# A change to a kernel

A Trainium2 kernel in raw Bass. Each change is traced through the code before it is run; then its result is given, and at the end why.

## The inputs

From the reference program:

~~~python
D_MODEL = 1024
BATCH = 1
SEQ = 256
DEPTH = 2
HEAD_DIM = 64
MOBA_HEADS = 8
DSA_HEADS = 8
MOBA_BLOCK = 256
MOBA_TOPK = 3
MOBA_QCHUNK = 32
DSA_TOPK = 256
DSA_QBLOCK = 128
IDX_HEADS = 4
IDX_DIM = 64
REL_BUCKETS = 32
REL_MAX_DIST = 1024
MLA_HEADS = 16
MLA_Q_RANK = 384
MLA_KV_RANK = 256
MLA_NOPE = 64
MLA_ROPE = 32
MLA_V = 64
MLA_QK = MLA_NOPE + MLA_ROPE
MLA_QBLOCK = 128
ROPE_BASE = 10000.0
D_FF_DENSE = 2816
N_EXPERTS = 8
TOP_K = 2
D_FF_EXPERT = 3584
EPS = 1e-6
EVEN_IN_SIZES = [MOBA_HEADS * HEAD_DIM] * 3 + [DSA_HEADS * HEAD_DIM] * 3 + [IDX_HEADS * IDX_DIM, IDX_DIM, IDX_HEADS]
D_IN_EVEN = sum(EVEN_IN_SIZES)
ODD_IN_SIZES = [MLA_Q_RANK, MLA_KV_RANK, MLA_ROPE]
D_IN_ODD = sum(ODD_IN_SIZES)
kernel_name = "hybrid_moba_dsa_mla_moe"
_drawn_inputs = setup_inputs
def setup_inputs(seed: int = 0) -> dict:
    key = jax.random.key(seed)
    ks = iter(jax.random.split(key, 40))
    f32 = jnp.float32
    def w(shape, fan_in):
        return jax.random.normal(next(ks), shape, f32) * (fan_in ** -0.5)
    def gain(shape):
        return 1.0 + 0.1 * jax.random.normal(next(ks), shape, f32)
    NE = (DEPTH + 1) // 2
    NO = DEPTH // 2
    return {
        "x": jax.random.normal(next(ks), (BATCH, SEQ, D_MODEL), f32),
        "rel_bias": 0.5 * jax.random.normal(next(ks), (REL_BUCKETS, MOBA_HEADS + DSA_HEADS), f32),
        "mix_norm_e": gain((NE, D_MODEL)),
        "w_in_e": w((NE, D_MODEL, D_IN_EVEN), D_MODEL),
        "moba_q_norm": gain((NE, HEAD_DIM)),
        "moba_k_norm": gain((NE, HEAD_DIM)),
        "dsa_q_norm": gain((NE, HEAD_DIM)),
        "dsa_k_norm": gain((NE, HEAD_DIM)),
        "w_out_e": w((NE, (MOBA_HEADS + DSA_HEADS) * HEAD_DIM, D_MODEL), (MOBA_HEADS + DSA_HEADS) * HEAD_DIM),
        "ffn_norm_e": gain((NE, D_MODEL)),
        "w_gate_e": w((NE, D_MODEL, D_FF_DENSE), D_MODEL),
        "w_up_e": w((NE, D_MODEL, D_FF_DENSE), D_MODEL),
        "w_down_e": w((NE, D_FF_DENSE, D_MODEL), D_FF_DENSE),
        "mix_norm_o": gain((NO, D_MODEL)),
        "w_in_o": w((NO, D_MODEL, D_IN_ODD), D_MODEL),
        "q_a_norm": gain((NO, MLA_Q_RANK)),
        "kv_a_norm": gain((NO, MLA_KV_RANK)),
        "w_uq": w((NO, MLA_Q_RANK, MLA_HEADS * MLA_QK), MLA_Q_RANK),
        "w_ukv": w((NO, MLA_KV_RANK, MLA_HEADS * (MLA_NOPE + MLA_V)), MLA_KV_RANK),
        "mla_q_norm": gain((NO, MLA_QK)),
        "mla_k_norm": gain((NO, MLA_QK)),
        "w_out_o": w((NO, MLA_HEADS * MLA_V, D_MODEL), MLA_HEADS * MLA_V),
        "ffn_norm_o": gain((NO, D_MODEL)),
        "w_router": w((NO, D_MODEL, N_EXPERTS), D_MODEL),
        "b_router": 0.01 * jax.random.normal(next(ks), (NO, N_EXPERTS), f32),
        "w_gate_o": w((NO, N_EXPERTS, D_MODEL, D_FF_EXPERT), D_MODEL),
        "w_up_o": w((NO, N_EXPERTS, D_MODEL, D_FF_EXPERT), D_MODEL),
        "w_down_o": w((NO, N_EXPERTS, D_FF_EXPERT, D_MODEL), D_FF_EXPERT),
    }
def setup_inputs(seed=0):
    import zlib
    import numpy as np
    out = dict(_drawn_inputs(seed))
    spreads = {}
    factors = {}
    for name, (base, spread) in spreads.items():
        noise = np.random.default_rng([zlib.crc32(name.encode()), seed]).standard_normal(out[name].shape)
        drawn = base * np.exp(spread * noise) if base else spread * noise
        out[name] = __import__('jax').numpy.asarray(drawn.astype(out[name].dtype))
    for name, factor in factors.items():
        out[name] = (out[name] * factor).astype(out[name].dtype)
    return out
~~~

## The kernel

This version passes the check below. Parts that the changes do not touch are left out, as marked.

~~~python
import concourse.bass as bass
from concourse import mybir
from contextlib import ExitStack
P = 128
S = 256
TT = S // P
D = 1024
DC = D // P
HD = 64
NH = 16
IDXH = 4
BUCKETS = 32
FFD = 2816
QR, KVR, ROPE = 384, 256, 32
QKD = 96
NE = 8
FFE = 3584
DSA_KEEP = 64
EPS = 1e-6
MASKED = -1e30
TAKEN = -3e38
K_ID, K_IOTA, K_TRI, K_ONES = 0, 128, 256, 384
# ... lines 23 to 25 left out
K_ALL = 1024
LOG = 384
RAW = 7
STG = 3
CW = 2048
NT = 512
G_MIX_E, G_FFN_E, G_MIX_O, G_FFN_O, G_QA, G_KVA, G_HEAD, G_MLA, G_ROWS = 0, 8, 16, 24, 32, 35, 37, 41, 43
IDXW = IDXH * HD + HD + IDXH
FF_TILES = -(-FFD // NT)
# ... lines 35 to 37 left out
GROUPS = 4
GH = NH // GROUPS
def hybrid_trunk(nc, x, rel_bias, mix_norm_e, w_in_e, moba_q_norm, moba_k_norm, dsa_q_norm,
# ... lines 41 to 52 left out
    IN_TILES = [(6 * NT, IDXW)] + [(n * NT, NT) for n in range(6)]
    IN_TURN = [0, 1, 2, None, 3, 4, None]
    C_IN = plan([rows(w_in_e, kh * 512, 4, c, n) for c, n in IN_TILES for kh in range(2)])
    C_OUTE = plan([rows(w_out_e, kh * 512, 4, n * NT, NT) for n in range(2) for kh in range(2)])
    FF_W = [min(NT, FFD - j * NT) for j in range(FF_TILES)]
    C_FF = plan([rows(w, kh * 512, 4, j * NT, FF_W[j]) for j in range(FF_TILES)
                 for w in (w_gate_e, w_up_e) for kh in range(2)])
    C_FD = plan([rows(w_down_e, q * 256, 2, 0, D) for q in range(FFD // 256)])
    LAT = [(0, QR), (QR, KVR + ROPE)]
    C_LAT = plan([rows(w_in_o, kh * 512, 4, c, n) for c, n in LAT for kh in range(2)])
    C_HEADS = plan([a for g in range(GROUPS) for a in
                    (rows(w_uq, 0, 3, g * GH * QKD, GH * QKD), rows(w_ukv, 0, 2, g * GH * P, GH * P))])
    C_OUTO = plan([rows(w_out_o, kh * 512, 4, n * NT, NT) for n in range(2) for kh in range(2)])
    C_ROUTE = plan([rows(w_router, 0, DC, 0, NE)])
    C_MOE = len(chunks)
    with ExitStack() as ctx:
        sems = {}
        def sem(name):
            if name not in sems:
                sems[name] = ctx.enter_context(nc.semaphore(name))
            return sems[name]
        def sb(name, shape, dt=f32):
            return ctx.enter_context(nc.sbuf_tensor(name, shape, dt))
        raw = sb("raw", [P, RAW, CW])
        w_hi = sb("w_hi", [P, STG, CW], f32r)
        w_lo = sb("w_lo", [P, STG, CW], f32r)
        X = sb("X", [P, TT, D])
        a_hi = sb("a_hi", [P, DC, S], f32r)
        a_lo = sb("a_lo", [P, DC, S], f32r)
        cst = sb("cst", [P, K_ALL])
# ... lines 83 to 88 stand in the diff
        pos = sb("pos", [P, TT, 2 * NE])
        comb = sb("comb", [P, TT, NE])
        need = sb("need", [1, NE], i32)
        ident = cst[:, K_ID:K_ID + P]
        iota = cst[:, K_IOTA:K_IOTA + P]
        mask = cst[:, K_MASK:K_MASK + LOG]
        arena_words = 18976
        arena = sb("arena", [P, arena_words])
        base = nc.sbuf_base - 4 * arena_words
        def place(at, name, shape, dt=f32):
            n = 1
            for v in shape[1:]:
                n *= v
            assert at + n <= arena_words, (name, at + n)
            return nc.alloc_sbuf_tensor_at(name, shape, dt, offset=base + 4 * at), at + n
        xn, z = place(0, "xn", [P, TT, D])
# ... lines 105 to 123 left out
        act_hi, z = place(z0, "act_hi", [P, FFD // P, S], f32r)
        act_lo, z = place(z, "act_lo", [P, FFD // P, S], f32r)
# ... lines 126 to 128 left out
        latn, z = place(z0, "latn", [P, TT, QR + KVR])
        rot, _ = place(z0, "rot", [P, 2, TT * GH * ROPE])
        lat_hi, z = place(z, "lat_hi", [P, 5, S], f32r)
# ... lines 132 to 134 left out
        lat_lo, z = place(z, "lat_lo", [P, 5, S], f32r)
        kpe, z = place(z, "kpe", [P, TT, ROPE])
        qkT, z = place(z, "qkT", [P, NH, 2 * S])
        kpj, _ = place(z, "kpj", [P, TT * ROPE])
        qk, z = place(z, "qk", [P, 2, 2 * TT * GH, QKD])
        sq1, z = place(z, "sq1", [P, TT * (QR + KVR)])
        gbc, z = place(z, "gbc", [P, 2, ROPE])
        rtab, z = place(z, "rtab", [P, 2, 2, TT, ROPE])
        h_hi, z = place(z0, "h_hi", [P, TT, D], f32r)
        h_lo, z = place(z, "h_lo", [P, TT, D], f32r)
        zr = z
        ffg, _ = place(zr, "ffg", [P, D])
# ... lines 147 to 156 left out
        PS = ctx.enter_context(nc.psum_tensor("PS", [P, 8, NT], f32))
        bias_dram = nc.dram_tensor("bias_scratch", [16, LOG], f32)
        raw_full = [sem(f"raw_full{i}") for i in range(RAW)]
        hi_done, lo_done, mm_done = sem("hi_done"), sem("lo_done"), sem("mm_done")
# ... lines 161 to 166 left out
            sp.dma_start(X[:, :, :], x[0].rearrange("(t p) d -> p t d", p=P)).then_inc(sem("x_in"), 16)
            sp.dma_start(cst[:, :], consts).then_inc(sem("x_in"), 16)
# ... lines 169 to 204 left out
        def _(act):
# ... lines 206 to 215 left out
            def split(c):
# ... lines 217 to 219 left out
                if c >= STG:
                    act.wait_ge(mm_done, c - STG + 1)
                n = chunks[c].shape[1] * chunks[c].shape[2]
                nc.scalar.activation(w_hi[:, c % STG, 0:n], raw[:, c % RAW, 0:n], ACT.Copy).then_inc(hi_done, 1)
            def split_to(c):
# ... lines 225 to 241 stand in the diff
                        nc.scalar.activation(a_hi[:, 2 * c:2 * c + 2, :],
                                             PS[:, 4 + c, :].rearrange("p (d t) -> p d t", d=2), ACT.Copy)\
                            .then_inc(sem("norm_hi"), 2)
                        continue
                    for d in range(2):
# ... lines 247 to 252 stand in the diff
                        h = h0 + s - 3
                        act.wait_ge(sem("at_tr"), h + 1)
                        if h >= 2:
                            act.wait_ge(sem("at_pv"), h - 1)
                        nc.scalar.activation(probs_t[:, h % 2, :], PS[:, 6 + h % 2, 0:LOG], ACT.Copy)\
                            .then_inc(sem("at_pt"), 1)
                    if s < n:
                        h = h0 + s
                        act.wait_ge(sem("at_max"), h + 1)
                        nc.scalar.activation(logits[:, h % 4, 0:P], logits[:, h % 4, 0:P], ACT.Exp,
                                             bias=nm[:, h, 0:1], accum_out=rs[:, h, 0:1]).then_inc(sem("at_exp"), 1)
                        nc.scalar.activation(logits[:, h % 4, P:LOG], logits[:, h % 4, P:LOG], ACT.Exp,
                                             bias=nm[:, h, 1:2], accum_out=rs[:, h, 1:2]).then_inc(sem("at_exp"), 1)
                    if s >= 4 and (h0 + s - 4) % 2:
                        h = h0 + s - 4
# ... lines 268 to 276 stand in the diff
                    bank = 4 + 2 * (m % 2) + half
                    src = PS[:, bank, :].rearrange("p (d t) -> p d t", d=2)
                    if m == 0:
                        if half == 0:
# ... lines 281 to 289 left out
            for n in range(7):
                split_to(min(C_IN + 2 * n + 4, C_OUTE + 1))
                m = IN_TURN[n]
                if m:
# ... lines 294 to 299 left out
                    nc.scalar.activation(st[:, 64:80], st[:, 48:64], ACT.Sqrt).then_inc(sem("qk_rt"), 1)
                if n >= 1 and IN_TURN[n - 1] is not None:
                    qk_evac(IN_TURN[n - 1])
                if n == 2:
                    for h in range(IDXH):
                        act.wait_ge(sem("idx_mm"), h + 1)
                        if h >= 2:
                            act.wait_ge(sem("idx_acc"), 2 * (h - 1))
# ... lines 308 to 315 stand in the diff
                    act.wait_ge(sem("ff_tr"), k + 1)
                    nc.scalar.activation(act_hi[:, 2 * k:2 * k + 2, :],
                                         PS[:, 4 + k % 4, :].rearrange("p (d t) -> p d t", d=2), ACT.Copy)\
                        .then_inc(sem("ff_hi"), 1)
            for k in range(4 * FF_TILES + 4):
                split_to(max(nsplit[0], C_FF + k + 1))
                if k % 4 == 3 and k // 4 < FF_TILES:
                    j = k // 4
                    w = FF_W[j]
                    act.wait_ge(mm_done, C_FF + 4 * j + 2)
                    if j >= 1:
                        act.wait_ge(sem("up_read"), j)
# ... lines 328 to 352 stand in the diff
                    for s, col in enumerate((G_ROWS + 4, G_MLA + 1)):
                        nc.scalar.activation(qkT[0:QKD, h, s * S:(s + 1) * S], PS[0:QKD, 6 + h % 2, s * S:(s + 1) * S],
                                             ACT.Copy, scale=gain[0:QKD, col:col + 1]).then_inc(sem("grp_ev"), 1)
            for g in range(GROUPS):
                qb, kb = 2 * (2 * g % 3), 2 * ((2 * g + 1) % 3)
                kv = PS[:, kb:kb + 2, :].rearrange("p t (h n) -> p t h n", h=GH)
                act.wait_ge(mm_done, C_HEADS + 2 * g + 1)
                if g >= 1:
                    act.wait_ge(sem("grp_sqread"), 2 * g)
                nc.scalar.activation(sq1[:, 0:TT * QR].rearrange("p (t n) -> p t n", t=TT),
                                     PS[:, qb:qb + 2, 0:GH * QKD], ACT.Square).then_inc(sem("grp_sq"), 1)
# ... lines 364 to 395 left out
            def result(i):
                act.wait_ge(mm_done, C_MOE + (i + 1) * EXPERT_CHUNKS)
                nc.scalar.activation(y_hi[:, :].rearrange("p (a n) -> p a n", a=2), PS[:, 2:4, :], ACT.Copy,
                                     scale=st[:, 90:91]).then_inc(sem("moe_yhi"), 1)
# ... lines 400 to 443 left out
        def _(dve):
            steps = [0]
            def step(ins):
                steps[0] += 1
                ins.then_inc(sem("dve_step"), 1)
                dve.wait_ge(sem("dve_step"), steps[0])
            nsplit = [0]
            def split(c):
# ... lines 452 to 455 left out
                nc.vector.tensor_tensor(w_lo[:, c % STG, 0:n], raw[:, c % RAW, 0:n], w_hi[:, c % STG, 0:n],
                                        ALU.subtract).then_inc(lo_done, 1)
            def split_to(c):
# ... lines 459 to 482 stand in the diff
                        nc.vector.tensor_tensor(a_lo[:, 2 * c:2 * c + 2, :],
                                                PS[:, 4 + c, :].rearrange("p (d t) -> p d t", d=2),
                                                a_hi[:, 2 * c:2 * c + 2, :], ALU.subtract).then_inc(sem("norm_lo"), 2)
                        continue
                    for d in range(2):
                        dc = 2 * c + d
                        nc.vector.scalar_tensor_tensor(out=a_lo[:, dc, :], in0=PS[:, 4 + c, d * S:(d + 1) * S],
# ... lines 490 to 495 stand in the diff
                        h = h0 + s
# ... lines 497 to 499 left out
                        bank = PS[:, 4 + h % 2, :]
                        if bias:
                            nc.vector.tensor_tensor(logits[:, h % 4, 0:P], bank[:, 0:P], brev[:, h, 0:P][:, ::-1], ALU.add)
                            nc.vector.tensor_tensor(logits[:, h % 4, P:LOG], bank[:, P:LOG], brev[:, h, :][:, ::-1],
                                                    ALU.add).then_inc(sem("at_add"), 1)
# ... lines 505 to 514 left out
                    if 1 <= s <= n:
                        h = h0 + s - 1
                        dve.wait_ge(sem("at_exp"), 2 * h + 2)
                        nc.vector.reciprocal(rs[:, h, 2:4], rs[:, h, 0:2]).then_inc(sem("at_rcp"), 1)
                    if s >= 5 and (h0 + s - 5) % 2:
                        h = h0 + s - 5
                        dve.wait_ge(sem("at_ohi"), h // 2 + 1)
                        nc.vector.tensor_tensor(a_lo[:, h // 2 % 8, :], PS[:, h // 2 % 2, 0:S], a_hi[:, h // 2 % 8, :],
                                                ALU.subtract).then_inc(sem("at_olo"), 1)
# ... lines 524 to 526 left out
            nc.vector.tensor_copy(gain[:, 0:G_ROWS], PS[:, 0, 0:G_ROWS]).then_inc(sem("gain_copy"), 1)
            dve.wait_ge(sem("gain_copy"), 1)
            nc.vector.tensor_scalar(gain[:, G_ROWS:G_ROWS + 4], gain[:, G_HEAD:G_HEAD + 4], HD ** -0.5, None, ALU.mult)\
                .then_inc(sem("gain_set"), 1)
# ... lines 531 to 538 stand in the diff
                    step(nc.vector.max(top8[:, 8:16], score[:, P:LOG]))
                    nc.vector.match_replace(score[:, 0:P], top8[:, 0:8], score[:, 0:P], TAKEN)
                    step(nc.vector.match_replace(score[:, P:LOG], top8[:, 8:16], score[:, P:LOG], TAKEN))
            for n in range(7):
                split_to(min(C_IN + 2 * n + 4, C_OUTE + 1))
                dve.wait_ge(mm_done, C_IN + 2 * n + 2)
# ... lines 545 to 570 left out
                if n == 2:
                    for h in range(IDXH):
                        dve.wait_ge(sem("idx_relu"), h + 1)
                        for t, (a, b) in enumerate(((0, P), (P, LOG))):
                            if h:
                                dve.wait_ge(sem("idx_acc"), 2 * h - 1 + t)
                            nc.vector.scalar_tensor_tensor(out=score[:, a:b], in0=relu[:, h % 2, a:b],
                                                           scalar=st[:, 16 + 4 * t + h:17 + 4 * t + h],
                                                           in1=(score[:, a:b] if h else cst[:, K_MASK + a:K_MASK + b]),
                                                           op0=ALU.mult, op1=ALU.add).then_inc(sem("idx_acc"), 1)
                    dve.wait_ge(sem("idx_acc"), 2 * IDXH)
                if 3 <= n <= 6:
                    top_rounds(2 * (n - 3), 2 * (n - 2))
            step(nc.vector.tensor_scalar(dmask[:, :], score[:, :], TAKEN / 2, MASKED, ALU.is_gt, ALU.mult))
# ... lines 585 to 599 stand in the diff
                    dve.wait_ge(sem("ff_hi"), k + 1)
                    nc.vector.tensor_tensor(act_lo[:, 2 * k:2 * k + 2, :],
                                            PS[:, 4 + k % 4, :].rearrange("p (d t) -> p d t", d=2),
                                            act_hi[:, 2 * k:2 * k + 2, :], ALU.subtract).then_inc(sem("ff_lo"), 1)
            for k in range(4 * FF_TILES + 4):
                split_to(max(nsplit[0], C_FF + k + 1))
                if k % 4 == 1 and k >= 5:
# ... lines 607 to 609 left out
                    dve.wait_ge(mm_done, C_FF + 4 * j + 4)
                    if j >= 2:
                        dve.wait_ge(sem("ff_tr"), FB0[j - 1])
                    nc.vector.tensor_tensor(hn[:, j % 2, :, 0:w], PS[:, 2:4, 0:w], sg[:, :, 0:w], ALU.mult)\
# ... lines 614 to 645 stand in the diff
                    tab = cst[:, at:at + TT * 16].rearrange("p (t n) -> p t n", t=TT)
                    ins = nc.vector.tensor_tensor(rtab[:, s, b, :, :].rearrange("p t (a n) -> p t a n", a=2),
                                                  gbc[:, s, :].rearrange("p (a n) -> p a n", a=2).unsqueeze(1).to_broadcast([P, TT, 2, 16]),
                                                  tab.unsqueeze(2).to_broadcast([P, TT, 2, 16]), ALU.mult)
# ... lines 650 to 656 left out
            for g in range(GROUPS):
# ... lines 658 to 684 left out
                nc.vector.tensor_tensor(k4[:, :, :, 0:64], kv[:, :, :, 0:64],
                                        rk.unsqueeze(3).to_broadcast([P, TT, GH, 64]), ALU.mult).then_inc(sem("item_read"), 1)
# ... lines 687 to 692 left out
                for b in range(2):
                    ins = nc.vector.tensor_tensor(r2[b], xq, rtab[:, 0, b, :, :].unsqueeze(2).to_broadcast([P, TT, GH, ROPE]),
                                                  ALU.mult)
                step(ins)
                nc.vector.tensor_tensor(xq[:, :, :, 0:16], r2[0][:, :, :, 0:16], r2[1][:, :, :, 16:32], ALU.subtract)
                nc.vector.tensor_tensor(xq[:, :, :, 16:32], r2[0][:, :, :, 16:32], r2[1][:, :, :, 0:16], ALU.add)\
# ... lines 699 to 708 stand in the diff
            dve.wait_ge(mm_done, C_ROUTE + 1)
            R = lambda k: rt[:, k, 0:TT * NE].rearrange("p (t e) -> p t e", t=TT)
# ... lines 711 to 759 left out
            def result(i):
# ... lines 761 to 832 left out
        def _(pool):
            def heads(h0, n, logits):
                for h in range(h0, h0 + n):
                    pool.wait_ge(sem("at_rcp"), h + 1)
                    nc.gpsimd.tensor_scalar(logits[:, h % 4, 0:P], logits[:, h % 4, 0:P], rs[:, h, 2:3], None, ALU.mult)
                    nc.gpsimd.tensor_scalar(logits[:, h % 4, P:LOG], logits[:, h % 4, P:LOG], rs[:, h, 3:4], None,
                                            ALU.mult).then_inc(sem("at_norm"), 1)
# ... lines 840 to 845 left out
            with nc.allow_non_contiguous_dma(reason="a window of the table for each partition"):
                pool.dma_start(brev[:, :, :], bass.AP(bias_dram, 0, [[1, P], [LOG, NH], [1, S]]))\
# ... lines 848 to 858 stand in the diff
            def product(dst, xh, xl, wh, wl, first, last):
                nc.tensor.matmul(dst, xh, wh, start=first, stop=False)
                nc.tensor.matmul(dst, xh, wl, start=False, stop=False)
                return nc.tensor.matmul(dst, xl, wh, start=False, stop=last)
            def chunk(c, kn, n, body):
                pe.wait_ge(lo_done, c + 1)
# ... lines 865 to 890 stand in the diff
                        h = h0 + s
                        if h >= 2:
                            pe.wait_ge(sem("at_add"), h - 1)
                        bank = PS[:, 4 + h % 2, :]
                        nc.tensor.matmul(bank[:, 0:P], q_of(h, 0), k_of(h)[:, 0:P], start=True, stop=True)
                        nc.tensor.matmul(bank[:, P:LOG], q_of(h, 1), k_of(h), start=True, stop=True).then_inc(sem("at_qk"), 1)
# ... lines 897 to 914 left out
            pe.wait_ge(sem("x_in"), 32)
# ... lines 916 to 922 left out
            def turn_heads(m):
# ... lines 924 to 927 left out
                for half in range(2):
                    bank = 4 + 2 * (m % 2) + half
# ... lines 930 to 939 left out
            for n in range(7):
                if n >= 2:
                    pe.wait_ge(sem("tile_read"), n - 1)
# ... lines 943 to 949 stand in the diff
                    pe.wait_ge(sem("qk_evac"), 2)
# ... lines 951 to 968 left out
            def turn_ff(j):
                pe.wait_ge(sem("up_read"), j + 1)
                for k in range(FB0[j], FB0[j + 1]):
                    if k >= 4:
                        pe.wait_ge(sem("ff_lo"), k - 3)
                    for d in range(2):
                        for t in range(TT):
                            f = (2 * (k - FB0[j]) + d) * P
                            ins = nc.tensor.transpose(PS[:, 4 + k % 4, d * S + t * P:d * S + (t + 1) * P],
                                                      hn[:, j % 2, t, f:f + P], ident)
                    ins.then_inc(sem("ff_tr"), 1)
# ... lines 980 to 986 stand in the diff
            pe.wait_ge(sem("gate_read"), FF_TILES)
            pe.wait_ge(sem("up_read"), FF_TILES)
# ... lines 989 to 1017 stand in the diff
                    if h >= 2:
                        pe.wait_ge(sem("grp_ev"), 2 * (h - 1))
                    for s in range(2):
                        for t in range(TT):
                            ins = nc.tensor.transpose(PS[0:QKD, 6 + h % 2, s * S + t * P:s * S + (t + 1) * P],
# ... lines 1023 to 1028 stand in the diff
                        pe.wait_ge(sem("v_read"), (m - 2) // 2)
                if m % 2 == 0:
                    project(C_HEADS + m, 1, 3, GH * QKD, 2 * (m % 3), lat_hi, lat_lo, 0)
# ... lines 1032 to 1045 left out
                  lambda h, t: v1[:, t, (h - NH) * 64:(h - NH + 1) * 64], pT1)
            pe.wait_ge(sem("at_olo"), NH)
# ... lines 1048 to 1054 stand in the diff
            nc.tensor.matmul(PS[:, 4, 0:NE], tri, sel[0], start=True, stop=True)
            nc.tensor.matmul(PS[:, 5, 0:NE], ones, sel[0], start=True, stop=False)
# ... lines 1057 to 1059 left out
            pe.wait_ge(sem("hnat_lo"), 2)
# ... lines 1061 to 1076 left out
            def bring_back(n):
                pe.wait_ge(sem("moe_ylo"), n + 1)
                for s in range(4):
                    t, half = s // 2, s % 2
                    if s >= 2:
                        pe.wait_ge(sem("moe_add"), 4 * n + s - 1)
                    cols = slice(half * NT, (half + 1) * NT)
# ... lines 1084 to 1086 left out
            def echunk(i, k, kn, n, body):
                c = C_MOE + k
                pe.wait_ge(lo_done, c + 1 + i * EXPERT_CHUNKS)
                hi = w_hi[:, c % STG, :].rearrange("p (k n) -> p k n", k=kn)
                lo = w_lo[:, c % STG, :].rearrange("p (k n) -> p k n", k=kn)
# ... lines 1092 to 1099 left out
            def expert(i, follow, alone=False):
# ... lines 1101 to 1118 left out
                for q in range(FFE // P // 2):
# ... lines 1120 to 1124 left out
                    def body(hi, lo):
                        for kk in range(2):
                            f = 2 * q + kk
                            for half in range(2):
                                cols = slice(half * NT, (half + 1) * NT)
# ... lines 1130 to 1173 left out
    half = ROPE // 2
# ... lines 1175 to 1205 left out
~~~

## The check

Each version is built for the chip and then run in the instruction-level simulator with its race detector on. The run must end, and the outputs must be finite and agree with the reference within bounds. A version can fail by a data race, a semaphore race, a deadlock, NaN or inf, wrong values, a read of memory that it has not written, or a refusal by the build. The simulator fills memory that was never written with NaN and refuses most reads of bytes that still belong to an earlier tile.

## Change 1, to the kernel above

~~~diff
--- before.py
+++ after.py
@@ -83,6 +83,7 @@
         gain = sb("gain", [P, G_ROWS + 5])
         gate_bias = sb("gate_bias", [P, NE])
         st = sb("st", [P, 96])
+        nst = sb("nst", [P, 4, 13])
         nm = sb("nm", [P, 2 * NH, 2])
         top8 = sb("top8", [P, 16])
         rs = sb("rs", [P, 2 * NH, 4])
@@ -225,17 +226,26 @@
                 while nsplit[0] < c:
                     split(nsplit[0])
             def norm(q):
-                act.wait_ge(sem("x_in"), 32) if q == 0 else act.wait_ge(sem("resid"), q)
-                for t in range(TT):
-                    nc.scalar.activation(xn[:, t, :], X[:, t, :], ACT.Square,
-                                         accum_out=st[:, 2 * q + t:2 * q + t + 1]).then_inc(sem("norm_ss"), 1)
+                if q == 0:
+                    act.wait_ge(sem("x_in"), 32)
+                nc.scalar.activation(nst[:, q, 12:13], cst[:, K_ONES:K_ONES + 1], ACT.Sqrt)
+                for half in range(2):
+                    cols = slice(half * NT, (half + 1) * NT)
+                    if q:
+                        act.wait_ge(sem("resid"), 2 * (q - 1) + half + 1)
+                    for t in range(TT):
+                        nc.scalar.activation(xn[:, t, cols], X[:, t, cols], ACT.Square,
+                                             accum_out=nst[:, q, 2 * half + t:2 * half + t + 1]).then_inc(sem("norm_ss"), 1)
                 act.wait_ge(sem("norm_ms"), q + 1)
-                nc.scalar.activation(st[:, 16 + 2 * q:18 + 2 * q], st[:, 8 + 2 * q:10 + 2 * q], ACT.Sqrt)\
-                    .then_inc(sem("norm_rt"), 1)
-                if q == 3:
-                    act.wait_ge(sem("hn_set"), 2)
-                    for t in range(TT):
-                        nc.scalar.activation(h_hi[:, t, :], xn[:, t, :], ACT.Copy).then_inc(sem("hnat_hi"), 1)
+                nc.scalar.activation(nst[:, q, 8:10], nst[:, q, 6:8], ACT.Sqrt).then_inc(sem("norm_rt"), 1)
+                if q < 3:
+                    act.wait_ge(sem("norm_rc"), q + 1)
+                    for half in range(2):
+                        cols = slice(half * NT, (half + 1) * NT)
+                        nc.scalar.activation(xn[:, 1, cols], X[:, 1, cols], ACT.Copy, scale=nst[:, q, 11:12])\
+                            .then_inc(sem("norm_xn1"), 1)
+                if q == 0:
+                    act.wait_ge(sem("gain_set"), 1)
                 for c in range(4):
                     act.wait_ge(sem("norm_t"), 4 * q + c + 1)
                     if q == 3:
@@ -247,6 +257,10 @@
                         dc = 2 * c + d
                         nc.scalar.activation(a_hi[:, dc, :], PS[:, 4 + c, d * S:(d + 1) * S], ACT.Copy,
                                              scale=gain[:, 8 * q + dc:8 * q + dc + 1]).then_inc(sem("norm_hi"), 1)
+                if q == 3:
+                    act.wait_ge(sem("hn_set"), 4)
+                    for t in range(TT):
+                        nc.scalar.activation(h_hi[:, t, :], xn[:, t, :], ACT.Copy).then_inc(sem("hnat_hi"), 1)
             def heads(h0, n, logits, probs_t):
                 for s in range(n + 4):
                     if 3 <= s <= n + 2:
@@ -268,9 +282,8 @@
                         act.wait_ge(sem("at_pv"), h + 1)
                         nc.scalar.activation(a_hi[:, h // 2 % 8, :], PS[:, h // 2 % 2, 0:S], ACT.Copy)\
                             .then_inc(sem("at_ohi"), 1)
+            norm(0)
             split_to(STG)
-            act.wait_ge(sem("gain_set"), 1)
-            norm(0)
             def qk_evac(m):
                 for half in range(2):
                     act.wait_ge(sem("qk_tr"), 2 * m + half + 1)
@@ -308,8 +321,7 @@
                         nc.scalar.activation(relu[:, h % 2, :], PS[:, 4 + h % 2, 0:LOG], ACT.Relu).then_inc(sem("idx_relu"), 1)
             split_to(C_OUTE + STG)
             heads(0, NH, lg, pT)
-            split_to(C_FF)
-            split_to(C_FF + STG)
+            split_to(C_FF + 2)
             norm(1)
             def ff_evac(j):
                 for k in range(FB0[j], FB0[j + 1]):
@@ -328,25 +340,33 @@
                     nc.scalar.activation(sg[:, :, 0:w], PS[:, 0:2, 0:w], ACT.Silu).then_inc(sem("gate_read"), 1)
                 if k % 4 == 3 and k >= 7:
                     ff_evac((k - 7) // 4)
-            split_to(C_LAT + STG)
+            split_to(C_LAT + 2)
             norm(2)
             split_to(C_LAT + 4)
+            def lat_evac(ds):
+                for d in ds:
+                    bank, off = ((4, 0), (4, S), (5, 0), (6, 0), (6, S))[d]
+                    act.wait_ge(sem("lat_tr"), bank - 3)
+                    nc.scalar.activation(lat_hi[:, d, :], PS[:, bank, off:off + S], ACT.Copy,
+                                         scale=gain[:, G_QA + d:G_QA + d + 1]).then_inc(sem("lat_hi"), 1)
+            act.wait_ge(mm_done, C_LAT + 2)
+            for t in range(TT):
+                nc.scalar.activation(sq1[:, t * QR:(t + 1) * QR], PS[:, t, 0:QR], ACT.Square,
+                                     accum_out=st[:, 24 + t:25 + t]).then_inc(sem("lat_ss"), 1)
+            act.wait_ge(sem("lat_ms"), 1)
+            nc.scalar.activation(st[:, 34:36], st[:, 30:32], ACT.Sqrt).then_inc(sem("lat_rt"), 1)
+            split_to(C_HEADS + 2)
+            lat_evac((0, 1, 2))
             act.wait_ge(mm_done, C_LAT + 4)
+            for t in range(TT):
+                nc.scalar.activation(sq1[:, TT * QR + t * KVR:TT * QR + (t + 1) * KVR], PS[:, 2 + t, 0:KVR], ACT.Square,
+                                     accum_out=st[:, 26 + t:27 + t]).then_inc(sem("lat_ss"), 1)
+                nc.scalar.activation(kpj[:, t * ROPE:(t + 1) * ROPE], PS[:, 2 + t, KVR:KVR + ROPE], ACT.Square,
+                                     accum_out=st[:, 28 + t:29 + t]).then_inc(sem("lat_ss"), 1)
+            act.wait_ge(sem("lat_ms"), 2)
+            nc.scalar.activation(st[:, 36:38], st[:, 32:34], ACT.Sqrt).then_inc(sem("lat_rt"), 1)
+            lat_evac((3, 4))
             split_to(C_HEADS + 3)
-            for t in range(TT):
-                for col, bank, c0, n, junk in (
-                        (24, 0, 0, QR, sq1[:, t * QR:(t + 1) * QR]),
-                        (26, 2, 0, KVR, sq1[:, TT * QR + t * KVR:TT * QR + (t + 1) * KVR]),
-                        (28, 2, KVR, ROPE, kpj[:, t * ROPE:(t + 1) * ROPE])):
-                    nc.scalar.activation(junk, PS[:, bank + t, c0:c0 + n], ACT.Square,
-                                         accum_out=st[:, col + t:col + t + 1]).then_inc(sem("lat_ss"), 1)
-            act.wait_ge(sem("lat_ms"), 1)
-            nc.scalar.activation(st[:, 34:38], st[:, 30:34], ACT.Sqrt).then_inc(sem("lat_rt"), 1)
-            for d in range(5):
-                bank, off = ((4, 0), (4, S), (5, 0), (6, 0), (6, S))[d]
-                act.wait_ge(sem("lat_tr"), bank - 3)
-                nc.scalar.activation(lat_hi[:, d, :], PS[:, bank, off:off + S], ACT.Copy,
-                                     scale=gain[:, G_QA + d:G_QA + d + 1]).then_inc(sem("lat_hi"), 1)
             def group_evac(g, half):
                 for h in range(GH * g + 2 * half, GH * g + 2 * half + 2):
                     act.wait_ge(sem("grp_tr"), h + 1)
@@ -459,24 +479,23 @@
                 while nsplit[0] < c:
                     split(nsplit[0])
             def norm(q):
-                dve.wait_ge(sem("norm_ss"), 2 * q + 2)
-                nc.vector.tensor_scalar(st[:, 8 + 2 * q:10 + 2 * q], st[:, 2 * q:2 * q + 2], 1.0 / D, EPS,
-                                        ALU.mult, ALU.add).then_inc(sem("norm_ms"), 1)
+                dve.wait_ge(sem("norm_ss"), 4 * q + 2)
+                step(nc.vector.tensor_scalar(nst[:, q, 4:6], nst[:, q, 0:2], 1.0 / D, EPS, ALU.mult, ALU.add))
+                dve.wait_ge(sem("norm_ss"), 4 * q + 4)
+                nc.vector.scalar_tensor_tensor(out=nst[:, q, 6:8], in0=nst[:, q, 2:4], scalar=1.0 / D, in1=nst[:, q, 4:6],
+                                               op0=ALU.mult, op1=ALU.add).then_inc(sem("norm_ms"), 1)
                 dve.wait_ge(sem("norm_rt"), q + 1)
-                step(nc.vector.reciprocal(st[:, 24 - 24 + 40:42], st[:, 16 + 2 * q:18 + 2 * q]))
-                for t in range(TT):
-                    ins = nc.vector.tensor_scalar(xn[:, t, :], X[:, t, :], st[:, 40 + t:41 + t], None, ALU.mult)
-                    if q == 3:
-                        step(ins)
-                        ins = nc.vector.tensor_tensor(xn[:, t, :], xn[:, t, :], ffg[:, :], ALU.mult)
-                        ins.then_inc(sem("hn_set"), 1)
-                    else:
-                        ins.then_inc(sem("norm_xn"), 1)
-                if q == 3:
+                nc.vector.reciprocal(nst[:, q, 10:12], nst[:, q, 8:10]).then_inc(sem("norm_rc"), 1)
+                dve.wait_ge(sem("norm_rc"), q + 1)
+                for half in range(2):
+                    cols = slice(half * NT, (half + 1) * NT)
+                    if q < 3:
+                        nc.vector.tensor_scalar(xn[:, 0, cols], X[:, 0, cols], nst[:, q, 10:11], None, ALU.mult)\
+                            .then_inc(sem("norm_xn0"), 1)
+                        continue
                     for t in range(TT):
-                        dve.wait_ge(sem("hnat_hi"), t + 1)
-                        nc.vector.tensor_tensor(h_lo[:, t, :], xn[:, t, :], h_hi[:, t, :], ALU.subtract)\
-                            .then_inc(sem("hnat_lo"), 1)
+                        nc.vector.scalar_tensor_tensor(out=xn[:, t, cols], in0=X[:, t, cols], scalar=nst[:, q, 10 + t:11 + t],
+                                                       in1=ffg[:, cols], op0=ALU.mult, op1=ALU.mult).then_inc(sem("hn_set"), 1)
                 for c in range(4):
                     dve.wait_ge(sem("norm_hi"), 8 * q + 2 * c + 2)
                     if q == 3:
@@ -490,6 +509,11 @@
                                                        scalar=gain[:, 8 * q + dc:8 * q + dc + 1],
                                                        in1=a_hi[:, dc, :].bitcast(f32), op0=ALU.mult,
                                                        op1=ALU.subtract).then_inc(sem("norm_lo"), 1)
+                if q == 3:
+                    for t in range(TT):
+                        dve.wait_ge(sem("hnat_hi"), t + 1)
+                        nc.vector.tensor_tensor(h_lo[:, t, :], xn[:, t, :], h_hi[:, t, :], ALU.subtract)\
+                            .then_inc(sem("hnat_lo"), 1)
             def heads(h0, n, logits, bias):
                 for s in range(n + 5):
                     if s < n:
@@ -531,8 +555,8 @@
             dve.wait_ge(sem("gain_set"), 1)
             step(nc.vector.memset(gain[64:P, G_MLA:G_MLA + 2], 1.0))
             step(nc.vector.tensor_scalar(gain[:, G_ROWS + 4:G_ROWS + 5], gain[:, G_MLA:G_MLA + 1], QKD ** -0.5, None, ALU.mult))
+            norm(0)
             split_to(STG)
-            norm(0)
             def top_rounds(r0, r1):
                 for r in range(r0, r1):
                     nc.vector.max(top8[:, 0:8], score[:, 0:P])
@@ -585,15 +609,17 @@
             split_to(C_OUTE + STG)
             dve.wait_ge(sem("bias_in"), 16)
             heads(0, NH, lg, True)
-            def residual(c_last, bank, n, k):
-                dve.wait_ge(mm_done, c_last + 1)
-                ins = nc.vector.tensor_tensor(X[:, :, n * NT:(n + 1) * NT], X[:, :, n * NT:(n + 1) * NT],
-                                              PS[:, bank:bank + 2, :], ALU.add)
-                ins.then_inc(sem("resid"), 1) if n == 1 else None
-            split_to(C_OUTE + 4)
-            residual(C_OUTE + 1, 0, 0, 0)
-            residual(C_OUTE + 3, 2, 1, 0)
-            split_to(C_FF + STG)
+            def residual(n, result):
+                half = X[:, :, n * NT:(n + 1) * NT]
+                nc.vector.tensor_tensor(half, half, result, ALU.add).then_inc(sem("resid"), 1)
+            def residuals(c_out, c_next):
+                split_to(c_out + 4)
+                dve.wait_ge(mm_done, c_out + 2)
+                residual(0, PS[:, 0:2, :])
+                split_to(c_next)
+                dve.wait_ge(mm_done, c_out + 4)
+                residual(1, PS[:, 2:4, :])
+            residuals(C_OUTE, C_FF + 2)
             norm(1)
             def ff_evac(j):
                 for k in range(FB0[j], FB0[j + 1]):
@@ -614,32 +640,42 @@
                         .then_inc(sem("up_read"), 1)
                 if k % 4 == 3 and k >= 7:
                     ff_evac((k - 7) // 4)
-            split_to(C_LAT)
+            split_to(C_LAT + 1)
+            down = PS[:, 0:4, :].rearrange("p (t a) n -> p t a n", t=TT)
+            dve.wait_ge(sem("down_half"), 1)
+            residual(0, down[:, :, 0, :])
+            split_to(C_LAT + 2)
             dve.wait_ge(mm_done, C_LAT)
-            nc.vector.tensor_tensor(X[:, :, :].rearrange("p t (a n) -> p (t a) n", a=2),
-                                    X[:, :, :].rearrange("p t (a n) -> p (t a) n", a=2),
-                                    PS[:, 0:4, :], ALU.add).then_inc(sem("resid"), 1)
-            split_to(C_LAT + STG)
+            residual(1, down[:, :, 1, :])
             norm(2)
+            split_to(C_LAT + 4)
+            def lat_split(ds):
+                for d in ds:
+                    bank, off = ((4, 0), (4, S), (5, 0), (6, 0), (6, S))[d]
+                    dve.wait_ge(sem("lat_hi"), (2, 2, 3, 5, 5)[d])
+                    nc.vector.scalar_tensor_tensor(out=lat_lo[:, d, :], in0=PS[:, bank, off:off + S],
+                                                   scalar=gain[:, G_QA + d:G_QA + d + 1],
+                                                   in1=lat_hi[:, d, :].bitcast(f32), op0=ALU.mult, op1=ALU.subtract)\
+                        .then_inc(sem("lat_lo"), 1)
+            dve.wait_ge(sem("lat_ss"), 2)
+            nc.vector.tensor_scalar(st[:, 30:32], st[:, 24:26], 1.0 / QR, EPS, ALU.mult, ALU.add).then_inc(sem("lat_ms"), 1)
+            dve.wait_ge(sem("lat_rt"), 1)
+            step(nc.vector.reciprocal(st[:, 44:46], st[:, 34:36]))
+            for t in range(TT):
+                ins = nc.vector.tensor_scalar(latn[:, t, 0:QR], PS[:, t, 0:QR], st[:, 44 + t:45 + t], None, ALU.mult)
+            ins.then_inc(sem("lat_n"), 1)
+            split_to(C_HEADS + 2)
+            lat_split((0, 1, 2))
+            dve.wait_ge(sem("lat_ss"), 6)
+            nc.vector.tensor_scalar(st[:, 32:34], st[:, 26:28], 1.0 / KVR, EPS, ALU.mult, ALU.add).then_inc(sem("lat_ms"), 1)
+            dve.wait_ge(sem("lat_rt"), 2)
+            step(nc.vector.reciprocal(st[:, 46:48], st[:, 36:38]))
+            for t in range(TT):
+                nc.vector.tensor_copy(kpe[:, t, :], PS[:, 2 + t, KVR:KVR + ROPE])
+                ins = nc.vector.tensor_scalar(latn[:, t, QR:QR + KVR], PS[:, 2 + t, 0:KVR], st[:, 46 + t:47 + t], None, ALU.mult)
+            ins.then_inc(sem("lat_n"), 1)
+            lat_split((3, 4))
             split_to(C_HEADS + 3)
-            dve.wait_ge(sem("lat_ss"), 6)
-            nc.vector.tensor_scalar(st[:, 30:32], st[:, 24:26], 1.0 / QR, EPS, ALU.mult, ALU.add)
-            nc.vector.tensor_scalar(st[:, 32:34], st[:, 26:28], 1.0 / KVR, EPS, ALU.mult, ALU.add)\
-                .then_inc(sem("lat_ms"), 1)
-            dve.wait_ge(sem("lat_rt"), 1)
-            step(nc.vector.reciprocal(st[:, 44:48], st[:, 34:38]))
-            for t in range(TT):
-                nc.vector.tensor_scalar(latn[:, t, 0:QR], PS[:, t, 0:QR], st[:, 44 + t:45 + t], None, ALU.mult)
-                nc.vector.tensor_copy(kpe[:, t, :], PS[:, 2 + t, KVR:KVR + ROPE])
-                nc.vector.tensor_scalar(latn[:, t, QR:QR + KVR], PS[:, 2 + t, 0:KVR], st[:, 46 + t:47 + t], None, ALU.mult)\
-                    .then_inc(sem("lat_n"), 1)
-            for d in range(5):
-                bank, off = ((4, 0), (4, S), (5, 0), (6, 0), (6, S))[d]
-                dve.wait_ge(sem("lat_hi"), (2, 2, 3, 5, 5)[d])
-                nc.vector.scalar_tensor_tensor(out=lat_lo[:, d, :], in0=PS[:, bank, off:off + S],
-                                               scalar=gain[:, G_QA + d:G_QA + d + 1],
-                                               in1=lat_hi[:, d, :].bitcast(f32), op0=ALU.mult, op1=ALU.subtract)\
-                    .then_inc(sem("lat_lo"), 1)
             dve.wait_ge(sem("gbc_in"), 32)
             for b, at in enumerate((K_COS, K_SIN)):
                 for s in range(2):
@@ -699,10 +735,7 @@
                     .then_inc(sem("grp_qk"), 1)
                 split_to(C_HEADS + 2 * g + 5)
             heads(NH, NH, lg1, False)
-            split_to(C_OUTO + 4)
-            residual(C_OUTO + 1, 0, 0, 0)
-            residual(C_OUTO + 3, 2, 1, 0)
-            split_to(C_MOE)
+            residuals(C_OUTO, C_MOE)
             dve.wait_ge(sem("ffg_in"), 16)
             norm(3)
             dve.wait_ge(sem("bias8_in"), 16)
@@ -848,11 +881,11 @@
                     .then_inc(sem("bias_in"), 16)
             pool.dma_start(gate_bias[:, :], b_router.to_broadcast([P, NE])).then_inc(sem("bias8_in"), 16)
             heads(0, NH, lg)
-            pool.wait_ge(sem("resid"), 2)
+            pool.wait_ge(sem("resid"), 4)
             pool.dma_start(gbc[:, 0, :], mla_q_norm[:, 64:QKD].to_broadcast([P, ROPE])).then_inc(sem("gbc_in"), 16)
             pool.dma_start(gbc[:, 1, :], mla_k_norm[:, 64:QKD].to_broadcast([P, ROPE])).then_inc(sem("gbc_in"), 16)
             heads(NH, NH, lg1)
-            pool.wait_ge(sem("resid"), 3)
+            pool.wait_ge(sem("resid"), 6)
             pool.dma_start(ffg[:, :], ffn_norm_o.to_broadcast([P, D])).then_inc(sem("ffg_in"), 16)
         @block.tensor
         def _(pe):
@@ -865,26 +898,32 @@
                 hi = w_hi[:, c % STG, 0:kn * n].rearrange("p (k n) -> p k n", k=kn)
                 lo = w_lo[:, c % STG, 0:kn * n].rearrange("p (k n) -> p k n", k=kn)
                 body(hi, lo).then_inc(mm_done, 1)
-            def project(c0, nchunks, kn, n, bank, xh=a_hi, xl=a_lo, x0=0):
+            def project(c0, nchunks, kn, n, bank, xh=a_hi, xl=a_lo, x0=0, norm=None):
                 for q in range(nchunks):
                     def body(hi, lo):
                         for t in range(TT):
                             for k in range(kn):
                                 kk = x0 + q * kn + k
+                                if norm is not None and t == 0:
+                                    pe.wait_ge(sem("norm_lo"), 8 * norm + kk + 1)
                                 ins = product(PS[:, bank + t, 0:n], xh[:, kk, t * P:(t + 1) * P], xl[:, kk, t * P:(t + 1) * P],
                                               hi[:, k, :], lo[:, k, :], q == 0 and k == 0, q == nchunks - 1 and k == kn - 1)
                         return ins
                     chunk(c0 + q, kn, n, body)
             def norm(q):
-                pe.wait_ge(sem("norm_xn"), 2 * q + 2) if q < 3 else pe.wait_ge(sem("hn_set"), 2)
                 for c in range(4):
+                    if c % 2 == 0:
+                        if q < 3:
+                            pe.wait_ge(sem("norm_xn0"), 2 * q + c // 2 + 1)
+                            pe.wait_ge(sem("norm_xn1"), 2 * q + c // 2 + 1)
+                        else:
+                            pe.wait_ge(sem("hn_set"), c + 2)
                     for d in range(2):
                         for t in range(TT):
                             dc = 2 * c + d
                             ins = nc.tensor.transpose(PS[:, 4 + c, d * S + t * P:d * S + (t + 1) * P],
                                                       xn[:, t, dc * P:(dc + 1) * P], ident)
                     ins.then_inc(sem("norm_t"), 1)
-                pe.wait_ge(sem("norm_lo"), 8 * (q + 1))
             def heads(h0, n, q_of, k_of, v_of, probs_t):
                 for s in range(n + 4):
                     if s < n:
@@ -943,7 +982,7 @@
                 elif n == 0:
                     pe.wait_ge(sem("brow_set"), 1)
                     pe.wait_ge(sem("gain_copy"), 1)
-                project(C_IN + 2 * n, 2, 4, IN_TILES[n][1], 2 * (n % 2))
+                project(C_IN + 2 * n, 2, 4, IN_TILES[n][1], 2 * (n % 2), norm=0)
                 if n >= 1:
                     turn_after(n - 1)
                 if n == 2:
@@ -980,7 +1019,7 @@
             for j in range(FF_TILES):
                 if j:
                     pe.wait_ge(sem("gate_read"), j)
-                project(C_FF + 4 * j, 2, 4, FF_W[j], 0)
+                project(C_FF + 4 * j, 2, 4, FF_W[j], 0, norm=None if j else 1)
                 if j:
                     turn_ff(j - 1)
                 project(C_FF + 4 * j + 2, 2, 4, FF_W[j], 2)
@@ -989,29 +1028,33 @@
             for q in range(FFD // 256):
                 pe.wait_ge(sem("ff_lo"), q + 1)
                 def body(hi, lo):
-                    for t in range(TT):
-                        for k in range(2):
-                            f = 2 * q + k
-                            xs = [a[:, f, t * P:(t + 1) * P] for a in (act_hi, act_lo)]
-                            for half in range(2):
-                                cols = slice(half * NT, (half + 1) * NT)
+                    for half in range(2):
+                        cols = slice(half * NT, (half + 1) * NT)
+                        for t in range(TT):
+                            for k in range(2):
+                                f = 2 * q + k
+                                xs = [a[:, f, t * P:(t + 1) * P] for a in (act_hi, act_lo)]
                                 ins = product(PS[:, 2 * t + half, :], *xs, hi[:, k, cols], lo[:, k, cols],
                                               f == 0, f == FFD // P - 1)
+                        if half == 0 and q == FFD // 256 - 1:
+                            ins.then_inc(sem("down_half"), 1)
                     return ins
                 chunk(C_FD + q, 2, D, body)
                 if q == 1:
                     turn_ff(FF_TILES - 1)
             norm(2)
             for n in range(2):
-                project(C_LAT + 2 * n, 2, 4, LAT[n][1], 2 * n)
-            pe.wait_ge(sem("lat_n"), 2)
-            for d in range(5):
-                bank, off = ((4, 0), (4, S), (5, 0), (6, 0), (6, S))[d]
-                for t in range(TT):
-                    ins = nc.tensor.transpose(PS[:, bank, off + t * P:off + (t + 1) * P], latn[:, t, d * P:(d + 1) * P], ident)
-                if d in (1, 2, 4):
-                    ins.then_inc(sem("lat_tr"), 1)
-            pe.wait_ge(sem("lat_lo"), 5)
+                project(C_LAT + 2 * n, 2, 4, LAT[n][1], 2 * n, norm=None if n else 2)
+            def turn_lat(ds):
+                for d in ds:
+                    bank, off = ((4, 0), (4, S), (5, 0), (6, 0), (6, S))[d]
+                    for t in range(TT):
+                        ins = nc.tensor.transpose(PS[:, bank, off + t * P:off + (t + 1) * P], latn[:, t, d * P:(d + 1) * P], ident)
+                    if d in (1, 2, 4):
+                        ins.then_inc(sem("lat_tr"), 1)
+            pe.wait_ge(sem("lat_n"), 1)
+            turn_lat((0, 1, 2))
+            pe.wait_ge(sem("lat_lo"), 3)
             def turn_group(g, half):
                 pe.wait_ge(sem("grp_qk"), g + 1)
                 for h in range(GH * g + 2 * half, GH * g + 2 * half + 2):
@@ -1023,6 +1066,10 @@
                                                       qk[:, g % 2, (s * TT + t) * GH + h % GH, :], ident)
                     ins.then_inc(sem("grp_tr"), 1)
             for m in range(2 * GROUPS):
+                if m == 1:
+                    pe.wait_ge(sem("lat_n"), 2)
+                    turn_lat((3, 4))
+                    pe.wait_ge(sem("lat_lo"), 5)
                 if m >= 3:
                     pe.wait_ge(sem("item_read"), m - 2)
                     if m % 2 == 0:
@@ -1048,7 +1095,7 @@
             for n in range(2):
                 project(C_OUTO + 2 * n, 2, 4, NT, 2 * n)
             norm(3)
-            project(C_ROUTE, 1, DC, NE, 0)
+            project(C_ROUTE, 1, DC, NE, 0, norm=3)
             pe.wait_ge(sem("sel_set"), 1)
             tri, ones = cst[:, K_TRI:K_TRI + P], cst[:, K_ONES:K_ONES + P]
             sel = [rt[:, 6, t * NE:(t + 1) * NE] for t in range(TT)]
~~~

### Trace

1. Hunks in order.
- Allocation: new `nst` [P,4,13], 208 bytes per partition.
- ACT `norm`: squares in halves, `norm_ss` 4 per norm, `resid` 2 per stage, ACT scales `xn[:,1]`, new `norm_rc`/`norm_xn1`; `h_hi` copies move behind the evacuation.
- ACT order: `norm(0)` before `split_to(STG)`, `gain_set` wait moved inside; prefetch of C_FF and C_LAT cut to 2; latent part split into q (d 0-2) and kv (d 3-4).
- DVE: the matching `norm`, `residuals`, `down_half`, latent halves.
- Pool: `resid` 2 and 3 become 4 and 6.
- PE: `project(..., norm=)` waits `norm_lo` per k; `norm` waits per half; down projection is half-major; `turn_lat` is split.

2. Space. Arena 4·18976 = 75904; `raw` 57344; `w_hi`+`w_lo` 49152; `X` 8192; `a_hi`+`a_lo` 16384; `cst` 4096: together 211072. Small ones: gain 192, gate_bias 32, st 384, nm 256, top8 64, rs 512, pos 128, comb 64, need 32 = 1664. With `nst` 208 the total is 212944. The Trainium skill (SBUF page) gives 224 KiB less 16 KiB scratch, about 208 KiB = 212992. The total fits by 48 bytes, or by 32 if `nst` is rounded to 224. Whether the builder keeps further bytes for itself is not printed. This stays a risk, not a finding.

3. `nst` arithmetic. Squares accumulate into column `2*half+t`: columns 0:2 are half 0, 2:4 half 1. DVE forms 4:6 = ss0/D + EPS under `step`, then 6:8 = ss1/D + 4:6. EPS enters once. ACT writes 8:10, DVE writes 10:12, and the scalars are 10+t and 11 for t=1. Column 12 is written by a Sqrt of `K_ONES` and read by nobody; its input is covered by `x_in` 32. Values are right.

4. Norm counts. `norm_ss`: q=0 waits 2, 4; q=3 waits 14, 16 of 16. `norm_rc` q+1. `norm_xn0/1`: 2q+1 at c=0, 2q+2 at c=2; c=0,1 read columns 0..511. q=3: `hn_set` waits 2 and 4, and half-major order gives 2 after half 0. `norm_lo`: q<3 raises 1 per dc; q=3 raises 2 per c, and waits 25..32 are met at 26, 28, 30, 32. Each of these semaphores is raised by one engine in FIFO order, so no foreign increment can satisfy a wait.

5. Do both engines' writes of `xn` race? ACT squares all of `xn`; DVE writes `xn[:,0]` after `norm_ss` 4q+4. ACT's own rewrite of `xn[:,1]` follows `norm_rc`, which followed the same count. DVE reads X after its own residual writes: `resid` → ACT squares → `norm_ss` closes that.

6. Without the closing `norm_lo` wait, can PE overwrite banks 4-7? The first `project` after each norm uses banks 0,1 and waits through kk=7, so `norm_lo` reaches 8(q+1) before any later use of bank 4+. For q=3, `C_ROUTE` has kn=8, so 32 is reached before the `tri` matmul to bank 4. Evacuation per bank: DVE waits `norm_hi` 8q+2c+2, both ACT reads done. Closed.

7. `resid`: C_OUTE gives 1,2; down gives 3,4; C_OUTO gives 5,6. ACT waits 1,2 / 3,4 / 5,6. Pool's 4 and 6 fall at the old moments. ACT squares columns 0..511 while DVE updates 512..1023: disjoint.

8. Down projection. On q=10, half 0 ends after banks 0 and 2, then `down_half`; half 1 writes banks 1 and 3. `down[:, :, 0, :]` is bank 2t, so banks 0 and 2. The PSUM page's collision rule is by bank and quadrant; DVE and PE are on different banks. Each bank starts at f==0 and holds one group, so the reordering keeps accumulation. `residual(1)` waits `mm_done` C_LAT. The early squares write `xn` while PE still reads `act_hi/act_lo` from `z0`. Does `z0` overlap `xn`? `h_hi` sits at `z0` and is copied from live `xn`, so they are apart in a passing kernel.

9. Deadlock at prefetch. ACT `split_to(C_FF+2)`: c=C_FF+1 needs `mm_done` C_FF-1, supplied by the third C_OUTE chunk. DVE reaches `residual(0)` after splitting all four C_OUTE chunks, then splits to C_FF+2, whose `hi_done` ACT gives before norm(1). For C_LAT: DVE splits C_LAT (`mm_done` C_LAT-2), then C_LAT+1 (C_LAT-1), before needing C_LAT. After norm(2), c=C_LAT+3 needs C_LAT+1, which PE supplies once `norm_lo` is done. At C_OUTO, DVE's `split_to(C_MOE)` needs ACT's `hi_done` before norm(3); ACT's lines are left out, but the old DVE also split to C_MOE before `norm(3)`, so ACT's split could not sit behind that norm's handshake.

10. Start. ACT's norm(0) needs `norm_ms`/`norm_rc` from DVE, which first needs PE's gain transposes; PE's `norm(0)` then needs `norm_xn0/1`. Splits follow, and no norm step waits for a chunk. `gain_set` is taken before `scale=gain`. Could gain staging alias `xn`, now squared before `gain_set`? The staging lines are left out; it cannot be settled.

11. Latents, first part. ACT waits C_LAT+2 and reads banks 0,1 while PE writes 2,3. `lat_ss` 2, `lat_ms` 1, `lat_rt` 1, then DVE writes latn 0:384 and raises `lat_n` 1. DVE completes in FIFO order, so t=0 is done too. `split_to(C_HEADS+2)` needs `mm_done` C_LAT+3; the C_LAT chunks were already split, so it resolves. `turn_lat((0,1,2))` gives `lat_tr` 1,2; ACT gives `lat_hi` 3; DVE waits 2,2,3 so never shares a bank with ACT; `lat_lo` 3 releases m=0, which reads only d 0..2 and writes banks 0,1, already read.

12. Second part. `lat_ss` 6, `lat_ms` 2, `lat_n` 2; kpe copies precede the counted instruction. m=0 needs `lo_done` C_HEADS+1, already available. At m=1 PE waits `lat_n` 2, transposes into bank 6, `lat_tr` 3, `lat_hi` 5, `lat_lo` 5, then writes banks 2,3, already read. Only afterwards do ACT and DVE split C_HEADS+2, needing `mm_done` C_HEADS. No cycle.

13. `rot` shares `z0` with `latn`: 512 words cover latn t=0 columns 0:512, including d=3, now transposed later. Is DVE's rope write ordered? DVE's `lat_split((3,4))` waits `lat_hi` 5, which follows `lat_tr` 3. Closed. `kpj` under `qk` closes by `lat_ss` 6. `lat_hi` over `act_hi` closes by `mm_done` C_LAT+2.

14. `h_hi` moved after the q=3 evacuation: ACT waits `hn_set` 4, and PE waits `hnat_lo` 2 before the experts. DVE's `h_lo` reads its own `xn` through `hn_set` → `hnat_hi`. Ordered.

15. Weighing. No printed line gives a race, cycle or wrong value. The riskiest new access is DVE's read of banks 0 and 2 under the running last down chunk, closed by `ins.then_inc(sem("down_half"), 1)` with half 1 on banks 1 and 3. The remaining doubts are the 48 bytes of SBUF room and the unprinted staging placement. The forecast is a pass, with a build refusal for space as the main alternative.

Verdict before the run: it passes the check (chance of passing: 72 in 100).

### Result

The version was refused by the build.

~~~text
AssertionError: ran out of SBUF while allocating tensor arena (dt.float32[128, 18976]); need 75904B, have 75776B (base=153568, top=229344)
  line 1250, in kernel: hybrid_trunk(nc, *args)
  line 97, in hybrid_trunk: arena = sb("arena", [P, arena_words])
  line 75, in sb: return ctx.enter_context(nc.sbuf_tensor(name, shape, dt))
~~~

## Trying a fix

The build reports that `arena` needs 75904 bytes per partition and has 75776, from base 153568 to top 229344: short by 128. Step 2 of the trace counted only printed tensors and took the limit as 212992, so its margin of 48 bytes was not real; the actual base is higher than its sum. The line that sets this off is `nst = sb("nst", [P, 4, 13])`, 208 bytes, or 224 if rounded to 32. Without it the arena had about 96 bytes to spare. A repair can bring `nst` under that. Its four rows are never live together, because each norm's statistics are consumed before the next `resid`. One row of twelve words, plus a separate dummy word for each norm, takes 64 bytes. Cutting `arena_words` would instead depend on placements not printed.

~~~diff
--- before.py
+++ after.py
@@ -84,5 +84,5 @@
         gate_bias = sb("gate_bias", [P, NE])
         st = sb("st", [P, 96])
-        nst = sb("nst", [P, 4, 13])
+        nst = sb("nst", [P, 16])
         nm = sb("nm", [P, 2 * NH, 2])
         top8 = sb("top8", [P, 16])
@@ -229,5 +229,5 @@
                 if q == 0:
                     act.wait_ge(sem("x_in"), 32)
-                nc.scalar.activation(nst[:, q, 12:13], cst[:, K_ONES:K_ONES + 1], ACT.Sqrt)
+                nc.scalar.activation(nst[:, 12 + q:13 + q], cst[:, K_ONES:K_ONES + 1], ACT.Sqrt)
                 for half in range(2):
                     cols = slice(half * NT, (half + 1) * NT)
@@ -236,12 +236,12 @@
                     for t in range(TT):
                         nc.scalar.activation(xn[:, t, cols], X[:, t, cols], ACT.Square,
-                                             accum_out=nst[:, q, 2 * half + t:2 * half + t + 1]).then_inc(sem("norm_ss"), 1)
+                                             accum_out=nst[:, 2 * half + t:2 * half + t + 1]).then_inc(sem("norm_ss"), 1)
                 act.wait_ge(sem("norm_ms"), q + 1)
-                nc.scalar.activation(nst[:, q, 8:10], nst[:, q, 6:8], ACT.Sqrt).then_inc(sem("norm_rt"), 1)
+                nc.scalar.activation(nst[:, 8:10], nst[:, 6:8], ACT.Sqrt).then_inc(sem("norm_rt"), 1)
                 if q < 3:
                     act.wait_ge(sem("norm_rc"), q + 1)
                     for half in range(2):
                         cols = slice(half * NT, (half + 1) * NT)
-                        nc.scalar.activation(xn[:, 1, cols], X[:, 1, cols], ACT.Copy, scale=nst[:, q, 11:12])\
+                        nc.scalar.activation(xn[:, 1, cols], X[:, 1, cols], ACT.Copy, scale=nst[:, 11:12])\
                             .then_inc(sem("norm_xn1"), 1)
                 if q == 0:
@@ -481,19 +481,19 @@
             def norm(q):
                 dve.wait_ge(sem("norm_ss"), 4 * q + 2)
-                step(nc.vector.tensor_scalar(nst[:, q, 4:6], nst[:, q, 0:2], 1.0 / D, EPS, ALU.mult, ALU.add))
+                step(nc.vector.tensor_scalar(nst[:, 4:6], nst[:, 0:2], 1.0 / D, EPS, ALU.mult, ALU.add))
                 dve.wait_ge(sem("norm_ss"), 4 * q + 4)
-                nc.vector.scalar_tensor_tensor(out=nst[:, q, 6:8], in0=nst[:, q, 2:4], scalar=1.0 / D, in1=nst[:, q, 4:6],
+                nc.vector.scalar_tensor_tensor(out=nst[:, 6:8], in0=nst[:, 2:4], scalar=1.0 / D, in1=nst[:, 4:6],
                                                op0=ALU.mult, op1=ALU.add).then_inc(sem("norm_ms"), 1)
                 dve.wait_ge(sem("norm_rt"), q + 1)
-                nc.vector.reciprocal(nst[:, q, 10:12], nst[:, q, 8:10]).then_inc(sem("norm_rc"), 1)
+                nc.vector.reciprocal(nst[:, 10:12], nst[:, 8:10]).then_inc(sem("norm_rc"), 1)
                 dve.wait_ge(sem("norm_rc"), q + 1)
                 for half in range(2):
                     cols = slice(half * NT, (half + 1) * NT)
                     if q < 3:
-                        nc.vector.tensor_scalar(xn[:, 0, cols], X[:, 0, cols], nst[:, q, 10:11], None, ALU.mult)\
+                        nc.vector.tensor_scalar(xn[:, 0, cols], X[:, 0, cols], nst[:, 10:11], None, ALU.mult)\
                             .then_inc(sem("norm_xn0"), 1)
                         continue
                     for t in range(TT):
-                        nc.vector.scalar_tensor_tensor(out=xn[:, t, cols], in0=X[:, t, cols], scalar=nst[:, q, 10 + t:11 + t],
+                        nc.vector.scalar_tensor_tensor(out=xn[:, t, cols], in0=X[:, t, cols], scalar=nst[:, 10 + t:11 + t],
                                                        in1=ffg[:, cols], op0=ALU.mult, op1=ALU.mult).then_inc(sem("hn_set"), 1)
                 for c in range(4):
~~~

With 64 bytes for `nst`, the arena has at least 75920 bytes against 75904. Reuse is ordered: `norm_ms` and `resid` protect columns 0:4, `norm_rt` protects 6:8, `norm_rc` protects 8:10, and the scale reads in 10:12 finish before PE's products and the next residual. The dummy words stay apart. The refusal hid the whole run, so the unprinted staging placement or a count could still fail; a pass is more likely. Chance of passing: 77 in 100.

The patched version passed the check.

The run confirms that the smaller `nst` lets the arena fit, and that reusing one row in all four norms passes the race detector and the value check; the patched version was not run on a chip. The patch cures the fault for the check. It gives up only the separate statistics rows, adds no wait and keeps the rest of the change. The exact bytes left over are not shown.

## Why change 1 failed

The deciding rule comes from the build's message: the base at which `arena` starts, plus 4·`arena_words`, must not pass the top that the builder allows. A fixed-size arena takes no account of what is allocated before it, so each new tensor there uses up its margin. Before the change these lines were protected by that small margin alone, 80 to 96 bytes depending on how `nst` is rounded.

On a chip. The build refuses this version, so no program exists and nothing reaches a chip.

The trace in hindsight. Step 2 went wrong. It reached 212944 of 212992 bytes, called this "The total fits by 48 bytes", and left the builder's own bytes as "a risk, not a finding".

Its sum of the printed tensors is correct: 137040 bytes stand before the arena. Adding 16384 gives 153424, which is 144 below the real base. The real top is 32 below 224 KiB. These 176 bytes turn 48 spare into 128 short. How they divide between rounding, unprinted tensors and the builder is not printed.

The step took 208 KiB as available to the last byte. The Trainium skill's SBUF page says only "≈208 KiB usable". The printed code showed a new 208-byte tensor, an unchanged `arena_words = 18976`, and a remainder smaller than the addition itself. That called for a forecast of refusal, or near even odds, instead of 72. The trace named no second fault, and the run of the patched version showed none.

To carry over. When a change adds an SBUF tensor beside a fixed-size arena and leaves the arena alone, sum the bytes and treat a remainder of some tens of bytes against an approximate limit as a likely refusal, since the builder's own reservations may exceed it.
